# A change to a kernel

A Trainium2 kernel in Tile. Each change is traced through the code before it is run; then its result is given, and at the end why.

## The inputs

From the reference program:

~~~python
D_MODEL = 1024
BATCH = 1
SEQ = 512
DEPTH = 2
EPS = 1e-6
GLA_HEADS = 4
GLA_DK = 128
GLA_DV = 256
GLA_GATE_RANK = 16
GLA_GATE_TAU = 16.0
GLA_CHUNK = 64
GLA_PROJ = GLA_HEADS * (2 * GLA_DK + 2 * GLA_DV) + GLA_GATE_RANK
SWA_HEADS = 16
SWA_KV_HEADS = 4
SWA_GROUP = SWA_HEADS // SWA_KV_HEADS
SWA_HEAD_DIM = 64
SWA_WINDOW = 128
SWA_BLOCK = 128
ROT_DIM = SWA_HEAD_DIM // 4
ROPE_THETA = 500000.0
PEER_HEADS = 8
PEER_N_KEYS = 128
PEER_EXPERTS = PEER_N_KEYS * PEER_N_KEYS
PEER_TOPK = 16
PEER_QDIM = 256
PEER_BLOCK = 128
kernel_name = "yoco_gla_swa_sink_peer_block"
_drawn_inputs = setup_inputs
def setup_inputs(seed: int = 0) -> dict:
    key = jax.random.key(seed)
    ks = jax.random.split(key, 24)
    n_a = DEPTH // 2
    n_b = DEPTH - n_a
    D = D_MODEL
    f32 = jnp.float32
    def nrm(k, shape, scale):
        return jax.random.normal(k, shape, f32) * scale
    positions = (jax.random.randint(ks[2], (BATCH, 1), 0, 4096, dtype=jnp.int32)
                 + jnp.arange(SEQ, dtype=jnp.int32)[None, :])
    return {
        "x": nrm(ks[0], (BATCH, SEQ, D), 1.0),
        "c": nrm(ks[1], (BATCH, D), 1.0),
        "positions": positions,
        "mod_w": nrm(ks[3], (DEPTH, D, 6 * D), 0.5 * D ** -0.5),
        "mod_b": nrm(ks[4], (DEPTH, 6 * D), 0.02),
        "norm_g": 1.0 + nrm(ks[5], (DEPTH, 2, D), 0.02),
        "gla_w_in": nrm(ks[6], (n_a, D, GLA_PROJ), D ** -0.5),
        "gla_w_g2": nrm(ks[7], (n_a, GLA_GATE_RANK, GLA_HEADS * GLA_DK), GLA_GATE_RANK ** -0.5),
        "gla_b_g2": nrm(ks[8], (n_a, GLA_HEADS * GLA_DK), 0.1),
        "gla_norm_g": 1.0 + nrm(ks[9], (n_a, GLA_DV), 0.02),
        "gla_w_out": nrm(ks[10], (n_a, GLA_HEADS * GLA_DV, D), (GLA_HEADS * GLA_DV) ** -0.5),
        "kv_mod_w": nrm(ks[11], (D, 2 * D), 0.5 * D ** -0.5),
        "kv_mod_b": nrm(ks[12], (2 * D,), 0.02),
        "kv_norm_g": 1.0 + nrm(ks[13], (D,), 0.02),
        "kv_w": nrm(ks[14], (D, 2 * SWA_KV_HEADS * SWA_HEAD_DIM), D ** -0.5),
        "swa_w_q": nrm(ks[15], (n_b, D, SWA_HEADS * SWA_HEAD_DIM), D ** -0.5),
        "swa_sinks": nrm(ks[16], (n_b, SWA_HEADS), 0.5),
        "swa_w_out": nrm(ks[17], (n_b, SWA_HEADS * SWA_HEAD_DIM, D), (SWA_HEADS * SWA_HEAD_DIM) ** -0.5),
        "peer_w_q": nrm(ks[18], (DEPTH, D, PEER_HEADS * PEER_QDIM), D ** -0.5),
        "peer_subkeys": nrm(ks[19], (DEPTH, 2, PEER_N_KEYS, PEER_QDIM // 2), (PEER_QDIM // 2) ** -0.5),
        "peer_u": nrm(ks[20], (DEPTH, PEER_EXPERTS, D), D ** -0.5),
        "peer_v": nrm(ks[21], (DEPTH, PEER_EXPERTS, D), PEER_HEADS ** -0.5),
        "final_norm_g": 1.0 + nrm(ks[22], (D,), 0.02),
    }
def setup_inputs(seed=0):
    import zlib
    import numpy as np
    out = dict(_drawn_inputs(seed))
    spreads = {}
    factors = {'norm_g': 3.698,
     'gla_b_g2': 4.578,
     'gla_norm_g': 7.888,
     'kv_mod_b': 8.0,
     'kv_norm_g': 8.0,
     'swa_sinks': 64.0,
     'final_norm_g': 8.078}
    for name, (base, spread) in spreads.items():
        noise = np.random.default_rng([zlib.crc32(name.encode()), seed]).standard_normal(out[name].shape)
        drawn = base * np.exp(spread * noise) if base else spread * noise
        out[name] = __import__('jax').numpy.asarray(drawn.astype(out[name].dtype))
    for name, factor in factors.items():
        out[name] = (out[name] * factor).astype(out[name].dtype)
    return out
~~~

## The kernel

This version passes the check below. Parts that the changes do not touch are left out, as marked.

~~~python
import math
from contextlib import ExitStack, contextmanager
import concourse.bass as bass
import concourse.tile as tile
from concourse import mybir
from concourse.bass import ds, ts
from concourse.masks import make_identity
from concourse._compat import with_exitstack
F32 = mybir.dt.float32
F32R = mybir.dt.float32r
F16 = mybir.dt.float16
I32 = mybir.dt.int32
# ... lines 13 to 15 left out
AX = mybir.AxisListType
PSUM = bass.MemoryType.PSUM
P = 128
D = 1024
KT = 8
S = 512
NB = 4
EPS = 1e-6
HG = 4
DV = 256
CH = 64
NH = 8
NK = 128
TOPK = 16
NE = NK * NK
ROWS = [16, 8, 5, 4, 3, 2, 2, 2] + [1] * 8
NCAND = sum(ROWS)
STARTS = [sum(ROWS[:a]) for a in range(16)]
TD = 384
# ... lines 35 to 41 stand in the diff
def kernel_body(ctx, tc, x, c_col, pos, mod_w, mod_b, norm_g, w_in, w_gl, w_g2, b_g2, gla_ng, gla_wo,
                      kv_mod_w, kv_mod_b, kv_ng, kv_w, swa_wq, sinks, swa_wo, peer_wq, subk, peer_u, peer_v,
                      u_t, v_t, fin_g, out):
    nc = tc.nc
    const = ctx.enter_context(tc.tile_pool(name="const", bufs=1))
    mid = ctx.enter_context(tc.tile_pool(name="mid", bufs=1))
    dram = ctx.enter_context(tc.tile_pool(name="dram", bufs=1, space=bass.MemoryType.DRAM))
    psa = ctx.enter_context(tc.tile_pool(name="psa", bufs=1, space=PSUM))
    class Env:
        turn = 0
    marks = {}
    def prio(base):
        class _Prio:
            def __enter__(self):
                self.save = tc.cur_priority
                tc.cur_priority = marks.get(base, base)
            def __exit__(self, *a):
                marks[base] = tc.cur_priority
                tc.cur_priority = self.save
        return _Prio()
# ... lines 62 to 65 left out
    ident = const.tile([P, P], F32, tag="ident", name="ident")
# ... lines 67 to 69 left out
    epsb = const.tile([P, 1], F32, tag="epsb", name="epsb")
# ... lines 71 to 74 left out
    iob = const.tile([P, NK, TG], F16, tag="iob", name="iob")
    nc.gpsimd.iota(iob, [[1, NK], [0, TG]], base=0, channel_multiplier=0, allow_small_or_imprecise_dtypes=True)
# ... lines 77 to 83 left out
    grow = [dram.tile([1, D], F32, name=f"grow{l}", tag=f"grow{l}") for l in range(2)]
    xs = [dram.tile([P, D], F32, name=f"xs{b}", tag=f"xs{b}") for b in range(NB)]
    def ps_tile(env, kind):
        pool, tag, bufs = env.psum[kind]
        if not isinstance(tag, str):
            pool, tag, bufs = tag[env.turn % len(tag)]
            env.turn += 1
        return pool.tile([P, 512], F32, tag=tag, name=f"ps_{kind}", bufs=bufs)
    def stream_w(env, ap):
        pool, tag, n, bufs = env.w
        r = []
        for kt in range(0, KT, n):
            t = pool.tile([P, n, 512], F32, tag=tag, name="w", bufs=bufs)
            nc.sync.dma_start(t, ap[kt // 4, :, kt % 4:kt % 4 + n, :])
            r.append(t)
# ... lines 99 to 105 stand in the diff
                nc.vector.scalar_tensor_tensor(acc, w(kt), cs[:, kt:kt + 1], acc, op0=ALU.mult, op1=ALU.add)
            with tc.high_priority():
                col = ps_tile(env, "tr")
                for q in range(4):
                    nc.tensor.matmul(col[:, q:q + 1], acc[:, ts(q, P)], ones1, start=True, stop=True)
                nc.vector.tensor_tensor(r[:, ts(ch, 4)], col[:, 0:4], b_sb[:, ts(ch, 4)], op=ALU.add)
    def mod_scale(sc, g, name):
        a = const.tile([P, KT], F32, tag=name, name=name)
        nc.vector.scalar_tensor_tensor(a, sc, 1.0, g, op0=ALU.add, op1=ALU.mult)
        return a
    def rstd_of(env, src, n, scr):
        ss = env.small.tile([P, 1], F32, tag="ss", name="ss")
        nc.scalar.activation(scr, src, AF.Square, accum_out=ss)
        sd = env.small.tile([P, 1], F32, tag="sd", name="sd")
        nc.scalar.activation(sd, ss, AF.Sqrt, bias=epsb, scale=1.0 / n)
        r = env.small.tile([P, 1], F32, tag="rs", name="rs")
        nc.vector.reciprocal(r, sd)
        return r
# ... lines 124 to 130 stand in the diff
                nc.tensor.transpose(pt[:, ts(q, P)], xn[:, ts(half * 4 + q, P)], ident)
            for m, (A, B, hT) in enumerate(mods):
                for q in range(4):
                    kt = half * 4 + q
                    if m:
                        nc.vector.tensor_scalar(hT[:, kt, :], pt[:, ts(q, P)], A[:, kt:kt + 1], B[:, kt:kt + 1],
                                                op0=ALU.mult, op1=ALU.add)
                    else:
                        nc.scalar.activation(hT[:, kt, :], pt[:, ts(q, P)], AF.Identity, bias=B[:, kt:kt + 1],
                                             scale=A[:, kt:kt + 1])
    def transpose8(env, src, dst):
        for half in range(2):
            pt = ps_tile(env, "tr")
# ... lines 144 to 146 left out
    def bcast_half(env, col, half, dst):
        pt = ps_tile(env, "tr")
        for q in range(4):
            kt = half * 4 + q
            nc.tensor.matmul(pt[:, ts(q, P)], col[:, kt:kt + 1].to_broadcast([P, P]), ident, start=True, stop=True)
        nc.scalar.copy(dst, pt)
    def gated_add(env, X, half, y, gate):
        t = env.tmp.tile([P, 512], F32, tag=env.t2k, name="ga")
        nc.vector.tensor_tensor(t, y, gate, op=ALU.mult)
        nc.vector.tensor_tensor(X[:, ts(half, 512)], X[:, ts(half, 512)], t, op=ALU.add)
# ... lines 157 to 207 left out
        pool, n, bufs = env.w3
        for kt in range(0, KT, n):
# ... lines 210 to 220 left out
    def mm3(out, pairs):
        for i, p in enumerate(pairs):
            mm3k(out, i, *p)
    def gla(mod, mod_first, mod_more, finish):
        left = ExitStack()
        gq = left.enter_context(tc.tile_pool(name="gq", bufs=1, reuse_waits="tile"))
        def mm_tile():
            return ps_tile(env, "mm")
        qt = gq.tile([P, HG, S], F32, name="qt")
# ... lines 230 to 242 left out
        with tc.tile_pool(name="gla", bufs=1, reuse_waits="tile") as gp1, \
                tc.tile_pool(name="glaps", bufs=1, space=PSUM, reuse_waits="tile") as gps:
# ... lines 245 to 254 left out
                xn = gp1.tile([P, D], F32, tag="xn", name="xn")
# ... lines 256 to 258 left out
                    pt = ps_tile(env, "tr")
# ... lines 260 to 302 left out
                pl = ps_tile(env, "tr")
# ... lines 304 to 308 left out
            for h in range(HG):
# ... lines 310 to 325 left out
                pt = ps_tile(env, "tr")
# ... lines 327 to 329 left out
            for ch in range(2, 6):
# ... lines 331 to 333 left out
                        mm3k(pvs[b], kt, hHg[:, kt, ts(b, P)], hLg[:, kt, ts(b, P)], wh, wl)
                for b, pv in enumerate(pvs):
                    if ch < 4:
                        nc.scalar.copy(V[:, b, ts(ch - 2, 512)], pv)
                    else:
                        nc.scalar.activation(SG[:, b, ts(ch - 4, 512)], pv, AF.Silu)
            mod_more()
# ... lines 341 to 357 stand in the diff
                    nc.vector.copy_predicated(sc, mask, psc[:, :P])
                    for i in range(2):
                        lo = b * P + i * CH
                        hs = slice(i * CH, (i + 1) * CH)
                        nc.tensor.matmul(po[hs, :], sc[hs, hs], V[hs, b, ts(h, DV)], start=True, stop=False)
                        nc.tensor.matmul(po[hs, :], qt[:, h, lo:lo + CH], st[:, h, :], start=False, stop=True)
# ... lines 364 to 371 left out
                oT = g2.tile([P, KT, P], F32, name="oT")
                for half in range(2):
                    pt = ps_tile(env, "tr")
# ... lines 375 to 380 left out
                for ch in range(2):
                    w = stream_w(env, gla_wo[ch])
                    py = mm_tile()
# ... lines 384 to 403 left out
        nc.vector.tensor_tensor(eq, codes.unsqueeze(2).to_broadcast([P, 16, NH, TOPK]), k4, op=ALU.is_equal)
# ... lines 405 to 458 left out
        nc.vector.tensor_tensor(g, g, rs.unsqueeze(2).to_broadcast([P, NH, TOPK]), op=ALU.mult)
        return g, i1, i2
    def route_front(env, l, hT, rp):
        v16 = rp.tile([P, 16, TOPK], F32, tag="v16", name="v16")
        i16 = rp.tile([P, 16, TOPK], U32, tag="i16", name="i16")
        wpool, wtag, _, wbufs = env.w
        for ch in range(4):
            pq = ps_tile(env, "mm")
# ... lines 467 to 471 left out
            qq = env.big.tile([P, 512], F32, tag=env.qq, name="qq")
            nc.scalar.copy(qq, pq)
            psc = ps_tile(env, "sc")
            for q in range(4):
                nc.tensor.matmul(psc[:, ts(q, P)], qq[:, ts(q, P)], sk_sb[l][:, q % 2, :], start=True, stop=True)
            sc = env.tmp.tile([P, 512], F32, tag=env.t2k, name="scg", bufs=env.scb)
            nc.scalar.copy(sc, psc)
            topk16(rp, [(sc[:, ts(q, P)], v16[:, ch * 4 + q, :], i16[:, ch * 4 + q, :]) for q in range(4)], NK)
# ... lines 480 to 521 stand in the diff
                    nc.tensor.matmul(pm[:, t, :], o1[:, :, t], og[:, 1, :, t], start=False, stop=True)
                for e in range(2):
                    nc.scalar.mul(slot(2 * qt + e)[:, :, ts(t16, 16)],
                                  pm[:, :, ts(e, 16)].rearrange("p t i -> p i t"), 1.0 / GSC)
            def halves(own):
                if own:
                    return [da.tile([P, KT, P], F32R, tag=t, name=t) for t in ("UH", "UL")]
                return [dp.tile([P, D], F32R, tag=t, name=t).rearrange("p (k t) -> p k t", t=P) for t in ("VH", "VL")]
# ... lines 530 to 539 stand in the diff
                if i < NA:
                    src = ahead[:, i, :]
                else:
                    src = g
                    act(i, g)
                v = da.tile([P, D], F32, tag="uv", name="v", bufs=3)
                nc.sync.dma_start(v, v_t[l, i])
                VH, VL = (t.rearrange("p k t -> p (k t)") for t in halves(i < NA and i % 2))
# ... lines 548 to 551 left out
                split_rows(g, WH, WL)
                return VH, VL, WH, WL
            def stage2(i, VH, VL, WH, WL):
                for b in range(NBD):
                    for a, vv in ((WH, VH), (WH, VL), (WL, VH)):
                        for h in range(2):
# ... lines 558 to 568 stand in the diff
                q = i // 32
# ... lines 570 to 576 stand in the diff
                nxt = stage1(i + 1) if i + 1 < NK else None
# ... lines 578 to 594 stand in the diff
        transpose8(env, hT.rearrange("p k t -> p (k t)"), ht.rearrange("p (k t) -> p k t", t=P))
        for h in range(2):
            gt = env.tmp.tile([P, 512], F32, tag=env.t2k, name="gt")
            bcast_half(env, gcol, h, gt)
            nc.sync.dma_start(grow[l][:, ts(h, 512)], gt[0:1, :])
        return ht
    def gather_sel(env, l, hT, rp):
        g, i1, i2 = route_front(env, l, hT, rp)
        nc.vector.scalar_tensor_tensor(i2, i1, float(NK), i2, op0=ALU.mult, op1=ALU.add)
        if l:
            nc.vector.tensor_scalar_add(i2, i2, float(l * NE))
        ei = mid.tile([P, NH * TOPK], I32, tag="ei", name="ei")
        nc.vector.tensor_copy(ei, i2)
        gk = mid.tile([P, NH * TOPK], F32, tag="gk", name="gk")
        nc.vector.tensor_copy(gk, g.rearrange("p h k -> p (h k)"))
        return ei, gk
    def gather_back(l, at, ht, ei, gk):
# ... lines 612 to 617 left out
            return gb.tile([P, D], F32, tag="gw", name=name, bufs=4)
# ... lines 619 to 640 left out
        X = row("gx")
        nc.sync.dma_start(X, xs[0])
        nc.vector.tensor_tensor(y, y, gt, op=ALU.mult)
        nc.vector.tensor_tensor(y, y, X, op=ALU.add)
        if l == 0:
            nc.sync.dma_start(xs[0], y)
        else:
            fg, o = row("gfg"), row("gfo")
            nc.sync.dma_start(fg, fin_g.partition_broadcast(P))
            genv.small = gb
# ... lines 651 to 663 stand in the diff
        nc.scalar.copy(V_out, pk[:, 256:])
        rope(env, kk[:, :256], 4, b)
        pt = ps_tile(env, "tr")
        for i in range(2):
            nc.tensor.transpose(pt[:, ts(i, P)], kk[:, ts(i, P)], ident)
        nc.scalar.copy(KT_out, pt[:, :256].rearrange("p (i t) -> p i t", i=2))
    def swa_core(env, b, kp, Q, kv, oT):
        mts = [b - 1, b] if b else [b]
        W = len(mts) * P
        lo = 2 * P - W
        qT = env.big.tile([P, 4, P], F32, tag=env.qt, name="qTs", bufs=env.qtb)
        pt = ps_tile(env, "tr")
# ... lines 676 to 723 stand in the diff
        nc.sync.dma_start(X0, xs[0])
        hT = gp.tile([P, KT, P], F32, tag="gB", name="hTk")
        hTq = gp.tile([P, KT, P], F32, tag="gD", name="hTq")
        modulate_T(env, X0, (Ak, Bk, hT), (A, B, hTq))
        w = stream_w(env, kv_w)
        pk = ps_tile(env, "mm")
        for kt in range(KT):
            nc.tensor.matmul(pk, hT[:, kt, :], w(kt), start=kt == 0, stop=kt == KT - 1)
        kv_finish(env, 0, pk, K0, V0)
        Q = gp.tile([P, D], F32, tag="gC", name="Qg")
        for ch in range(2):
            w = stream_w(env, swa_wq[ch])
            pq = ps_tile(env, "mm")
# ... lines 737 to 740 left out
        oT = gp.tile([P, KT, P], F32, tag="gD", name="oTg")
        for kp in range(2):
            swa_core(env, 0, kp, Q[:, ts(kp, 512)], lambda mt: (K0, V0), oT)
        for ch in range(2):
            gt = gp.tile([P, 512], F32, tag="gate", name="gt1")
            bcast_half(env, mod[:, 16:24], ch, gt)
            w = stream_w(env, swa_wo[ch])
            py = ps_tile(env, "mm")
            for kt in range(KT):
                nc.tensor.matmul(py, oT[:, kt, :], w(kt), start=kt == 0, stop=kt == KT - 1)
            gated_add(env, X0, ch, py, gt)
        nc.sync.dma_start(xs[0], X0)
        return X0
    def peer_h(env, b, X, A, B, hT):
# ... lines 755 to 797 stand in the diff
                for b, pq in enumerate(project(hq, swa_wq[kp])):
                    Q.append(sp.tile([P, 512], F32, tag="Q", name="Q", bufs=3))
                    nc.scalar.copy(Q[b], pq)
                    rope(env, Q[b], 8, b + 1)
# ... lines 802 to 821 stand in the diff
    msk = const.tile([P, 2 * P], F32, tag="msk", name="msk")
    nc.gpsimd.memset(msk, 0.0)
    nc.gpsimd.affine_select(out=msk[:, 0:P], in_=msk[:, 0:P], compare_op=ALU.is_gt, fill=-1.0e30, base=0,
                            pattern=[[1, P]], channel_multiplier=-1)
    nc.gpsimd.affine_select(out=msk[:, P:], in_=msk[:, P:], compare_op=ALU.is_ge, fill=-1.0e30, base=0,
                            pattern=[[-1, P]], channel_multiplier=1)
# ... lines 828 to 836 stand in the diff
    K0 = mid.tile([P, 2, P], F32, tag="K0", name="K0")
    V0 = mid.tile([P, 256], F32, tag="V0", name="V0")
    sk_sb = [cload(subk[l], [P, 2, NK], f"sk{l}") for l in range(2)]
    penv = Env()
    penv.psum = {"tr": (psa, "pa", 1)}
    pro = tc.tile_pool(name="pro", bufs=1, side="right", reuse_waits="tile")
    pp = pro.__enter__()
    penv.tmp, penv.t2k = pp, "gacc"
    penv.w = (pp, "gw", 2, 3)
    cols = {}
# ... lines 847 to 858 left out
    gs = []
    def fin0(env, pool, b, xt):
        nc.sync.dma_start(xs[b], xt)
        hT = pool.tile([P, KT, P], F32, tag="hTd", name="hTd", bufs=2)
        renv = Env()
        renv.psum, renv.tmp, renv.t2k, renv.big, renv.qq, renv.w = env.rpsum, pool, "rsc", pool, "qq", (pool, "w", 2, 3)
        renv.scb = 4
        if b == 0:
            ht = gather_front(env, pool, 0, xt, hT, m0[:, 40:48], cols["A2"], m0[:, 24:32])
            with prio(R0):
                gs.append((ht, *gather_sel(renv, 0, hT, pool)))
        else:
            peer_h(env, b, xt, cols["A2"], m0[:, 24:32], hT)
            with prio(R0):
                route_block(renv, 0, b, hT, pool)
    R0, D0, SW, R1, D1, GG = (i * 1_000_000 for i in (1, 2, 3, 4, 5, 100))
# ... lines 875 to 892 stand in the diff
        return [pool.tile([P, D], F32, tag=f"XD{b}", name="XD") for b in range(NBD)]
    yctx = ExitStack()
    with prio(D0):
        Y, at = dense(0, yctx.enter_context(ypool()), D0 + 500_000)
# ... lines 897 to 926 stand in the diff
    def chunks(w):
        n = w.shape[1] // 512
        return np.ascontiguousarray(w.reshape(2, 4, P, n, 512).transpose(3, 0, 2, 1, 4))
    def col(v):
        return np.ascontiguousarray(np.moveaxis(v.reshape(v.shape[:-1] + (-1, P)), -1, 0))
    perm = []
    for base in (0, 8):
# ... lines 934 to 968 left out
def kernel(**inputs):
# ... lines 970 to 973 left out
    for name, a in layouts(inputs).items():
        arrays[f"in_{name}"] = a
        args.append(nc.dram_tensor(f"in_{name}", a.shape, mybir.dt.from_np(a.dtype), kind="ExternalInput").ap())
    args.append(nc.dram_tensor("out_0", (S, D), F32, kind="ExternalOutput").ap())
# ... lines 978 to 981 left out
~~~

## The check

Each version is built for the chip and then run in the instruction-level simulator with its race detector on. The run must end, and the outputs must be finite and agree with the reference within bounds. A version can fail by a data race, a semaphore race, a deadlock, NaN or inf, wrong values, a read of memory that it has not written, or a refusal by the build. The simulator fills memory that was never written with NaN and refuses most reads of bytes that still belong to an earlier tile. Tile gives a tile its slot at its first write; tiles of one tag take their slots in the order in which the code first writes them, while other ready work may be reordered; a deadlock over slots is found when the kernel is built.

## Change 1, to the kernel above

~~~diff
--- before.py
+++ after.py
@@ -35,7 +35,8 @@
 NBD = 3
 TG = 16
 OB = 2
-NA = 16
+NA = 12
+AHEAD = 4
 GSC = 2.0 ** 14
 PACE = [[1.0] * 16 + [2.25] * 16 + [2.9] * 64 + [3.5] * 32, [1.0] * 16 + [2.0] * 16 + [2.3] * 64 + [2.7] * 32]
 @with_exitstack
@@ -99,7 +100,7 @@
         return lambda kt: r[kt // n][:, kt % n, :]
     def gemv(env, w_ap, ch0, nchunk, b_sb, r):
         for ch in range(ch0, ch0 + nchunk):
-            acc = env.tmp.tile([P, 512], F32, tag=env.t2k, name="gacc", bufs=2)
+            acc = env.tmp.tile([P, 512], F32, tag="gacc", name="gacc", bufs=2)
             w = stream_w(env, w_ap[ch])
             nc.vector.tensor_scalar_mul(acc, w(0), cs[:, 0:1])
             for kt in range(1, KT):
@@ -124,7 +125,7 @@
     def modulate_T(env, X, *mods):
         xn = env.big.tile([P, D], F32, tag=env.xn, name="xn")
         r = rstd_of(env, X, D, xn)
-        nc.vector.tensor_scalar_mul(xn, X, r)
+        nc.scalar.mul(xn, X, r)
         for half in range(2):
             pt = ps_tile(env, "tr")
             for q in range(4):
@@ -341,17 +342,19 @@
         with tc.tile_pool(name="gla2", bufs=1, reuse_waits="tile") as g2, \
                 tc.tile_pool(name="glaps2", bufs=1, space=PSUM, reuse_waits="tile") as gps:
             env = Env()
-            env.psum = {"tr": (gps, "tr", 1), "mm": (gps, "mm", 2)}
+            env.psum = {"tr": (gps, "tr", 1), "mm": (gps, "mm", 2), "po": (gps, "po", 1)}
             env.rpsum = {"mm": (gps, "rA", 1), "sc": (gps, "rT", 1), "tr": (psa, "pm", 1)}
             env.tmp, env.t2k, env.small, env.big, env.xn = g2, "t2k", g2, g2, "O"
             env.w = (g2, "wo", 2, 3)
+            for k in ("mm", "po", "tr"):
+                ps_tile(env, k)
             gate = g2.tile([P, D], F32, tag="gate", name="gate")
             for half in range(2):
                 bcast_half(env, mod[:, 16:24], half, gate[:, ts(half, 512)])
             for b in range(NB):
                 O = g2.tile([P, D], F32, name="O")
                 for h in range(HG):
-                    po = gps.tile([P, DV], F32, tag="po", name="po")
+                    po = ps_tile(env, "po")[:, :DV]
                     psc = mm_tile()
                     nc.tensor.matmul(psc[:, :P], kt_[:, h, ts(b, P)], qt[:, h, ts(b, P)], start=True, stop=True)
                     sc = scT[h % 2]
@@ -480,42 +483,44 @@
         return route(rp, v16, i16)
     def route_block(env, l, b, hT, rp):
         g, i1, i2 = route_front(env, l, hT, rp)
-        sl = ts(b - 1, P)
+        e = b - 1
         pt = ps_tile(env, "tr")
         for q, t in enumerate((i1, i2, g.rearrange("p h k -> p (h k)"))):
             nc.tensor.transpose(pt[:, ts(q, P)], t, ident)
-        nc.scalar.copy(i1T[:, sl], pt[:, 0:P])
-        nc.scalar.copy(i2T[:, sl], pt[:, P:2 * P])
+        nc.scalar.copy(i1T[e], pt[:, 0:P])
+        nc.scalar.copy(i2T[e], pt[:, P:2 * P])
         gT = rp.tile([P, P], F32, tag="gT", name="gT")
         nc.scalar.mul(gT, pt[:, 2 * P:3 * P], GSC)
-        nc.vector.tensor_copy(ghl[:, 0, sl], gT)
-        nc.vector.tensor_tensor(ghl[:, 1, sl], gT, ghl[:, 0, sl], op=ALU.subtract)
+        nc.scalar.copy(ghl[e][:, 0, :], gT)
+        nc.vector.tensor_tensor(ghl[e][:, 1, :], gT, ghl[e][:, 0, :], op=ALU.subtract)
     def dense(l, yps, obase):
         Y = []
         first = []
         with tc.tile_pool(name="dna", bufs=1, reuse_waits="tile") as da, \
+                tc.tile_pool(name="dno", bufs=1, reuse_waits="tile") as do_, \
+                tc.tile_pool(name="dns", bufs=1, reuse_waits="tile") as ds_, \
                 tc.tile_pool(name="dnb", bufs=1, reuse_waits="tile") as dp, \
-                tc.tile_pool(name="dns", bufs=1, reuse_waits="tile") as ds_:
-            slots = [(ds_ if i else da).tile([P, 16, TD], F32, tag=f"wg{i}", name=f"wg{i}") for i in range(4)]
+                tc.tile_pool(name="dnw", bufs=1, reuse_waits="tile") as dw:
+            slots = [(dw if i == 3 else ds_ if i else da).tile([P, 16, TD], F32, tag=f"wg{i}", name=f"wg{i}")
+                     for i in range(4)]
             ahead = slots[0]
             def slot(m):
                 return slots[(1, 2, 3, 0)[m % 4]]
-            def group(qt, t16):
+            def group(qt, t16, base=obase):
                 if qt == 0:
-                    pm = yps.tile([P, 16, 32], F32, tag=f"y{t16 % 3}{t16 // 3 % 2}", name="pm0")
+                    pm = yps.tile([P, 16, 32], F32, tag=f"y{t16 % (3 if t16 < 16 else 6)}", name="pm0")
                 else:
                     pm = psa.tile([P, 16, 32], F32, tag="pm", name="pmb")
-                s16 = ts(t16, 16)
-                o1s = []
-                with prio(obase):
-                    o2 = dp.tile([P, 32, 16], F16, tag="o2", name="o2")
+                e, s16 = t16 // 8, ts(t16 % 8, 16)
+                with prio(base):
+                    o2 = do_.tile([P, 32, 16], F16, tag="o2", name="o2")
                     nc.vector.tensor_tensor(o2, iob[:, ts(qt, 32), :],
-                                            i2T[:, s16].unsqueeze(1).to_broadcast([P, 32, 16]), op=ALU.is_equal)
-                    og = dp.tile([P, 2, 32, 16], F16, tag="og", name="og", bufs=OB)
+                                            i2T[e][:, s16].unsqueeze(1).to_broadcast([P, 32, 16]), op=ALU.is_equal)
+                    og = do_.tile([P, 2, 32, 16], F16, tag="og", name="og", bufs=OB)
                     nc.vector.tensor_tensor(og, o2.unsqueeze(1).to_broadcast([P, 2, 32, 16]),
-                                            ghl[:, :, s16].unsqueeze(2).to_broadcast([P, 2, 32, 16]), op=ALU.mult)
-                    o1 = dp.tile([P, NK, 16], F16, tag="o1", name="o1", bufs=OB)
-                    nc.vector.tensor_tensor(o1, iob, i1T[:, s16].unsqueeze(1).to_broadcast([P, NK, 16]),
+                                            ghl[e][:, :, s16].unsqueeze(2).to_broadcast([P, 2, 32, 16]), op=ALU.mult)
+                    o1 = do_.tile([P, NK, 16], F16, tag="o1", name="o1", bufs=OB)
+                    nc.vector.tensor_tensor(o1, iob, i1T[e][:, s16].unsqueeze(1).to_broadcast([P, NK, 16]),
                                             op=ALU.is_equal)
                 for t in range(16):
                     nc.tensor.matmul(pm[:, t, :], o1[:, :, t], og[:, 0, :, t], start=True, stop=False)
@@ -530,10 +535,13 @@
             def act(i, out):
                 u = da.tile([P, KT, P], F32, tag="uv", name="u", bufs=3)
                 nc.sync.dma_start(u, u_t[l, i])
-                UH, UL = halves(True)
+                UH, UL = halves(i % 2 == 0 or not AHEAD <= i < NA)
                 split_rows(u, UH, UL)
                 pa = psa.tile([P, 512], F32, tag="pa", name="pa")
-                mm3(pa[:, :TD], [(UH[:, kt, :], UL[:, kt, :], hH[:, kt, :], hL[:, kt, :]) for kt in range(KT)])
+                for n, (uu, hh) in enumerate(((UH, hH), (UH, hL), (UL, hH))):
+                    for kt in range(KT):
+                        nc.tensor.matmul(pa[:, :TD], uu[:, kt, :], hh[:, kt, :], start=n + kt == 0,
+                                         stop=n == 2 and kt == KT - 1)
                 nc.scalar.activation(out, pa[:, :TD], AF.Gelu)
             def stage1(i):
                 g = dp.tile([P, TD], F32, tag="g", name="g")
@@ -558,11 +566,11 @@
                             nc.tensor.matmul(Y[b][h], a[:, ts(b, P)], vv[:, ts(h, 512)],
                                              start=i == 0 and a is WH and vv is VH,
                                              stop=i == NK - 1 and a is WL)
+            for t in range(TD // 16):
+                group(0, t, tc.cur_priority)
             for i in range(NA):
                 act(i, ahead[:, i, :])
-            for t in range(TD // 16):
-                group(0, t)
-            Y += [[yps.tile([P, 512], F32, tag=f"y{b}{h}", name="Y") for h in range(2)] for b in range(NBD)]
+            Y += [[yps.tile([P, 512], F32, tag=f"y{2 * b + h}", name="Y") for h in range(2)] for b in range(NBD)]
             cur = stage1(0)
             done = 0
             for i in range(NK):
@@ -570,7 +578,7 @@
                 if i % 32 == 0:
                     done = 0
                 if q < 3:
-                    want = (i - 15) * 24 // 16 if q == 0 else (i % 32 + 1) * 24 // 32
+                    want = (i - NA + 1) * 24 // (32 - NA) if q == 0 else (i % 32 + 1) * 24 // 32
                     while done < want:
                         group(q + 1, done)
                         done += 1
@@ -578,17 +586,20 @@
                 stage2(i, *cur)
                 cur = nxt
         return Y, first
-    def dense_end(fp, Y, gcol, X):
+    def dense_end(fp, l, Y, X, after):
         gate = fp.tile([P, D], F32, tag="gate", name="gate")
-        env = Env()
-        env.psum = {"tr": (psa, "pa", 1)}
-        env.tmp, env.t2k = fp, "t2k"
-        for h in range(2):
-            bcast_half(env, gcol, h, gate[:, ts(h, 512)])
+        nc.sync.dma_start(gate, grow[l].partition_broadcast(P))
         for b in range(NBD):
             nc.sync.dma_start(X[b], xs[b + 1])
+        env = Env()
+        env.tmp, env.t2k = fp, "t2k"
+        for b in range(NBD):
             for h in range(2):
                 gated_add(env, X[b], h, Y[b][h], gate[:, ts(h, 512)])
+            after(b)
+    def preload_sqrt(pool):
+        t = pool.tile([P, 1], F32, tag="pre", name="pre")
+        nc.scalar.activation(t, epsb, AF.Sqrt)
     def gather_front(env, rp, l, X, hT, gcol, A, B):
         modulate_T(env, X, (A, B, hT))
         ht = mid.tile([P, D], F32, tag="gY", name="htg")
@@ -651,13 +662,6 @@
             r = rstd_of(genv, y, D, o)
             nc.vector.scalar_tensor_tensor(o, y, r, fg, op0=ALU.mult, op1=ALU.mult)
             nc.sync.dma_start(out[ts(0, P), :], o)
-    def final(env, X, b):
-        fg = env.big.tile([P, D], F32, tag=env.fg, name="fg", bufs=env.fgb)
-        nc.sync.dma_start(fg, fin_g.partition_broadcast(P))
-        o = env.big.tile([P, D], F32, tag=env.xn, name="fo")
-        r = rstd_of(env, X, D, o)
-        nc.vector.scalar_tensor_tensor(o, X, r, fg, op0=ALU.mult, op1=ALU.mult)
-        nc.sync.dma_start(out[ts(b, P), :], o)
     def kv_finish(env, b, pk, KT_out, V_out):
         kk = env.tmp.tile([P, 512], F32, tag=env.t2k, name="kk")
         nc.scalar.copy(kk[:, :256], pk[:, :256])
@@ -676,48 +680,45 @@
         for q in range(4):
             nc.tensor.transpose(pt[:, ts(q, P)], Q[:, ts(q, P)], ident)
         nc.scalar.copy(qT, pt.rearrange("p (k t) -> p k t", t=P))
-        SC = env.big.tile([P, 4, 2, W], F32, tag=env.sc, name="SC", bufs=env.scs)
         nt = 512 // W
-        for tp in range(4 // nt):
-            for i in range(2):
+        for i in range(2):
+            SC = env.big.tile([P, 4, W], F32, tag=env.sc, name="SC", bufs=env.scs)
+            for tp in range(4 // nt):
                 pp = ps_tile(env, "pp")
                 for e in range(nt):
                     for mi, mt in enumerate(mts):
                         nc.tensor.matmul(pp[:, e * W + mi * P:e * W + (mi + 1) * P],
                                          qT[ts(i, 64), nt * tp + e, :], kv(mt)[0][ts(i, 64), kp, :],
                                          start=True, stop=True)
-                nc.vector.scalar_tensor_tensor(SC[:, ts(tp, nt), i, :], pp.rearrange("p (e m) -> p e m", e=nt),
+                nc.vector.scalar_tensor_tensor(SC[:, ts(tp, nt), :], pp.rearrange("p (e m) -> p e m", e=nt),
                                                64 ** -0.5, msk[:, lo:].unsqueeze(1).to_broadcast([P, nt, W]),
                                                op0=ALU.mult, op1=ALU.add)
-        S8 = SC.rearrange("p t i m -> p (t i) m")
-        sk8 = snk[:, ts(kp, 8)]
-        mx = env.small.tile([P, 8], F32, tag="mx", name="mx", bufs=env.scs)
-        nc.vector.tensor_reduce(mx, S8, AX.X, ALU.max)
-        nc.vector.tensor_tensor(mx, mx, sk8, op=ALU.max)
-        es = env.small.tile([P, 8], F32, tag="es", name="es", bufs=env.scs)
-        nc.vector.tensor_tensor(es, sk8, mx, op=ALU.subtract)
-        nc.scalar.activation(es, es, AF.Exp)
-        nm = env.small.tile([P, 8], F32, tag="nm", name="nm", bufs=env.scs)
-        nc.vector.tensor_scalar_mul(nm, mx, -1.0)
-        den = env.small.tile([P, 8], F32, tag="den", name="den", bufs=env.scs)
-        for h in range(8):
-            nc.scalar.activation(S8[:, h, :], S8[:, h, :], AF.Exp, bias=nm[:, h:h + 1], accum_out=den[:, h:h + 1])
-        nc.vector.tensor_tensor(den, den, es, op=ALU.add)
-        nc.vector.reciprocal(den, den)
-        nc.vector.tensor_tensor(S8, S8, den.unsqueeze(2).to_broadcast([P, 8, W]), op=ALU.mult)
-        pT = env.big.tile([P, 2, len(mts), 512], F32, tag=env.pT, name="pT", bufs=env.scs)
-        for i in range(2):
+            sk = snk.rearrange("p (k t i) -> p k i t", t=4, i=2)[:, kp, i, :]
+            mx = env.small.tile([P, 4], F32, tag="mx", name="mx", bufs=env.scs)
+            nc.vector.tensor_reduce(mx, SC, AX.X, ALU.max)
+            nc.vector.tensor_tensor(mx, mx, sk, op=ALU.max)
+            es = env.small.tile([P, 4], F32, tag="es", name="es", bufs=env.scs)
+            nc.vector.tensor_tensor(es, sk, mx, op=ALU.subtract)
+            nc.scalar.activation(es, es, AF.Exp)
+            nm = env.small.tile([P, 4], F32, tag="nm", name="nm", bufs=env.scs)
+            nc.vector.tensor_scalar_mul(nm, mx, -1.0)
+            den = env.small.tile([P, 4], F32, tag="den", name="den", bufs=env.scs)
+            for h in range(4):
+                nc.scalar.activation(SC[:, h, :], SC[:, h, :], AF.Exp, bias=nm[:, h:h + 1], accum_out=den[:, h:h + 1])
+            nc.vector.tensor_tensor(den, den, es, op=ALU.add)
+            nc.vector.reciprocal(den, den)
+            nc.vector.tensor_tensor(SC, SC, den.unsqueeze(2).to_broadcast([P, 4, W]), op=ALU.mult)
+            pT = env.big.tile([P, len(mts), 512], F32, tag=env.pT, name="pT", bufs=env.scs)
             for mi in range(len(mts)):
                 pt = ps_tile(env, "tr")
                 for j in range(4):
-                    nc.tensor.transpose(pt[:, ts(j, P)], SC[:, j, i, ts(mi, P)], ident)
-                nc.scalar.copy(pT[:, i, mi, :], pt)
-        po = ps_tile(env, "po")
-        for i in range(2):
+                    nc.tensor.transpose(pt[:, ts(j, P)], SC[:, j, ts(mi, P)], ident)
+                nc.scalar.copy(pT[:, mi, :], pt)
+            po = ps_tile(env, "po")
             for mi, mt in enumerate(mts):
-                nc.tensor.matmul(po[ts(i, 64), :], kv(mt)[1][:, ts(kp * 2 + i, 64)], pT[:, i, mi, :],
+                nc.tensor.matmul(po[ts(i, 64), :], kv(mt)[1][:, ts(kp * 2 + i, 64)], pT[:, mi, :],
                                  start=mi == 0, stop=mi == len(mts) - 1)
-        nc.scalar.copy(oT[:, ts(kp, 4), :], po.rearrange("p (k t) -> p k t", t=P))
+            nc.scalar.copy(oT[ts(i, 64), ts(kp, 4), :], po[ts(i, 64), :].rearrange("p (k t) -> p k t", t=P))
     def g_attn(gp, mod, Ak, Bk, A, B):
         env = genv
         X0 = gp.tile([P, D], F32, tag="gX", name="X0")
@@ -755,43 +756,66 @@
         modulate_T(env, X, (A, B, hT))
         split_rows(hT, hH[:, :, ts(b - 1, P)], hL[:, :, ts(b - 1, P)])
         return hT
-    def swa_d(mod, Ak, Bk, A, B, A4, B4, XD, rbase):
-        with tc.tile_pool(name="sd", bufs=1, reuse_waits="tile") as sp, \
-                tc.tile_pool(name="sr", bufs=1, side="right", reuse_waits="tile") as sr, \
-                tc.tile_pool(name="sdps", bufs=1, space=PSUM, reuse_waits="tile") as sps:
+    def swa_d(Y, yctx, mod, Ak, Bk, A, B, A4, B4, rbase):
+        with ExitStack() as stack, tc.tile_pool(name="sd", bufs=1, reuse_waits="tile") as sp, \
+                tc.tile_pool(name="sr", bufs=1, side="right", reuse_waits="tile") as sr:
             env = Env()
-            env.psum = {"mm": (sps, "mm", 3), "po": (sps, "rA", 1),
-                        "tr": (None, ((sps, "tr", 1), (sps, "rT", 1)), None),
-                        "pp": (None, ((psa, "pa", 1), (psa, "pm", 1)), None)}
             env.tmp, env.t2k, env.small, env.big = sp, "t2k", sp, sp
-            env.xn, env.qt, env.sc, env.pT, env.qtb, env.scs = "xn", "qT", "SC", "pT", 3, 2
+            env.xn, env.qt, env.sc, env.pT, env.qtb, env.scs = "xn", "qT", "SC", "pT", 3, 4
+            KD = [sp.tile([P, 2, P], F32, tag=f"KD{b}", name="KD") for b in range(NBD)]
+            VD = [sp.tile([P, 256], F32, tag=f"VD{b}", name="VD") for b in range(NBD)]
+            def h4k(name):
+                return sp.tile([P, KT, P], F32, tag="h4k", name=name, bufs=6)
+            for tag, n, bufs in (("Q", 512, 3), ("qT", 512, 3), ("SC", 1024, 4), ("pT", 1024, 4)):
+                sp.tile([P, n], F32, tag=tag, name=tag, bufs=bufs)
+            XD = xd_tiles(sp)
+            hk = [h4k("hTk") for _ in range(NBD)]
+            hq = [h4k("hTq") for _ in range(NBD)]
+            env.psum = {"tr": (psa, "pa", 1)}
+            preload_sqrt(sp)
+            dense_end(sp, 0, Y, XD, lambda b: modulate_T(env, XD[b], (Ak, Bk, hk[b]), (A, B, hq[b])))
+            yctx.close()
+            sps = stack.enter_context(tc.tile_pool(name="sdps", bufs=1, space=PSUM, reuse_waits="tile"))
+            env.psum = {f"m{b}": (sps, f"m{b}", 1) for b in range(NBD)}
+            env.psum["pp"] = (None, ((psa, "pa", 1), (psa, "pm", 1)), None)
+            late = {"tr": (sps, "tr", 1), "po": env.psum["m1"], "mm": env.psum["m0"]}
             env.w = (sp, "w", 2, 3)
             renv = Env()
-            renv.psum = {"mm": (sps, "rA", 1), "sc": (sps, "rT", 1), "tr": (psa, "pm", 1)}
+            renv.psum = {"mm": (sps, "rA", 1), "sc": (sps, "rT", 1), "tr": env.psum["m2"]}
             renv.tmp, renv.t2k, renv.big, renv.qq, renv.scb = sr, "rsc", sr, "qq", 2
             renv.w = (sr, "w", 2, 3)
-            KD = [sp.tile([P, 2, P], F32, tag=f"KD{b}", name="KD") for b in range(NBD)]
-            VD = [sp.tile([P, 256], F32, tag=f"VD{b}", name="VD") for b in range(NBD)]
+            for k in ("m0", "m1", "m2"):
+                ps_tile(env, k)
+            env.psum |= late
+            ps_tile(env, "tr")
+            env.psum |= {"tr": (None, ((sps, "tr", 1), (sps, "rT", 1)), None), "po": (sps, "rA", 1)}
             def kv(mt):
                 return (K0, V0) if mt == 0 else (KD[mt - 1], VD[mt - 1])
-            def h4k(name):
-                return sp.tile([P, KT, P], F32, tag="h4k", name=name, bufs=6)
             def project(hTs, ap):
                 w = stream_w(env, ap)
-                pqs = [ps_tile(env, "mm") for _ in range(NBD)]
+                pqs = [ps_tile(env, f"m{b}") for b in range(NBD)]
                 for kt in range(KT):
                     for b in range(NBD):
                         nc.tensor.matmul(pqs[b], hTs[b][:, kt, :], w(kt), start=kt == 0, stop=kt == KT - 1)
                 return pqs
-            hk = [h4k("hTk") for _ in range(NBD)]
-            hq = [h4k("hTq") for _ in range(NBD)]
-            for b in range(NBD):
-                modulate_T(env, XD[b], (Ak, Bk, hk[b]), (A, B, hq[b]))
             for b, pk in enumerate(project(hk, kv_w)):
                 kv_finish(env, b + 1, pk, KD[b], VD[b])
-            gate = sp.tile([P, D], F32, tag="gate", name="gate")
+            gate = sp.tile([P, D], F32, tag="gate", name="gate1")
             for h in range(2):
                 bcast_half(env, mod[:, 16:24], h, gate[:, ts(h, 512)])
+            def finish(b):
+                for ch in range(2):
+                    w = stream_w(env, swa_wo[ch])
+                    py = ps_tile(env, "mm")
+                    for kt in range(KT):
+                        nc.tensor.matmul(py, oT[b - 1][:, kt, :], w(kt), start=kt == 0, stop=kt == KT - 1)
+                    gated_add(env, XD[b - 1], ch, py, gate[:, ts(ch, 512)])
+                nc.sync.dma_start(xs[b], XD[b - 1])
+                hT = h4k("hTd")
+                env.psum["tr"] = env.psum["m0"]
+                peer_h(env, b, XD[b - 1], A4, B4, hT)
+                with prio(rbase):
+                    route_block(renv, 1, b, hT, sr)
             oT = []
             for kp in range(2):
                 Q = []
@@ -802,20 +826,11 @@
                 for b in range(NBD):
                     if kp == 0:
                         oT.append(h4k("oTs"))
+                    if kp:
+                        env.psum |= late
                     swa_core(env, b + 1, kp, Q[b], kv, oT[b])
-            env.psum["tr"] = (sps, "tr", 1)
-            for b in range(1, NB):
-                for ch in range(2):
-                    w = stream_w(env, swa_wo[ch])
-                    py = ps_tile(env, "mm")
-                    for kt in range(KT):
-                        nc.tensor.matmul(py, oT[b - 1][:, kt, :], w(kt), start=kt == 0, stop=kt == KT - 1)
-                    gated_add(env, XD[b - 1], ch, py, gate[:, ts(ch, 512)])
-                nc.sync.dma_start(xs[b], XD[b - 1])
-                hT = h4k("hTd")
-                peer_h(env, b, XD[b - 1], A4, B4, hT)
-                with prio(rbase):
-                    route_block(renv, 1, b, hT, sr)
+                    if kp:
+                        finish(b + 1)
     co, sn = rope_tables()
     snk = const.tile([P, 16], F32, tag="snk", name="snk")
     nc.sync.dma_start(snk, sinks.partition_broadcast(P))
@@ -828,9 +843,9 @@
     m0 = const.tile([P, 48], F32, tag="m0", name="m0")
     m1 = const.tile([P, 48], F32, tag="m1", name="m1")
     mk = const.tile([P, 16], F32, tag="mk", name="mk")
-    i1T = mid.tile([P, TD], F16, tag="i1T", name="i1T")
-    i2T = mid.tile([P, TD], F16, tag="i2T", name="i2T")
-    ghl = mid.tile([P, 2, TD], F16, tag="ghl", name="ghl")
+    i1T = [mid.tile([P, P], F16, tag=f"i1T{b}", name="i1T") for b in range(NBD)]
+    i2T = [mid.tile([P, P], F16, tag=f"i2T{b}", name="i2T") for b in range(NBD)]
+    ghl = [mid.tile([P, 2, P], F16, tag=f"ghl{b}", name="ghl") for b in range(NBD)]
     hH = mid.tile([P, KT, TD], F32R, tag="hH", name="hH")
     hL = mid.tile([P, KT, TD], F32R, tag="hL", name="hL")
     a0 = mid.tile([P, NH * TOPK], F32, tag="a0", name="a0")
@@ -875,18 +890,13 @@
     G1 = D0 - 500_000
     gla(m0, mod_first, mod_more, fin0)
     pro.__exit__(None, None, None)
-    A2, Ak, A3, A4 = (cols[k] for k in ("A2", "Ak", "A3", "A4"))
+    Ak, A3, A4 = (cols[k] for k in ("Ak", "A3", "A4"))
     gb = ctx.enter_context(tc.tile_pool(name="gb", bufs=1, side="right", reuse_waits="tile"))
     genv = Env()
     genv.psum = {k: (psa, "pm", 1) for k in ("tr", "mm", "pp", "po", "sc")}
     genv.scs = 1
-    genv.xn, genv.qt, genv.sc, genv.pT, genv.qq = "gA", "gB", "gA", "gB", "gA"
+    genv.xn, genv.qt, genv.sc, genv.pT, genv.qq = "gA", "gB", "gA", "gate", "gA"
     genv.w, genv.qtb, genv.scb = (gb, "gw", 2, 4), 1, 1
-    @contextmanager
-    def g_pool():
-        with tc.tile_pool(name="gf", bufs=1, side="right", reuse_waits="tile") as gf:
-            genv.tmp, genv.t2k, genv.small, genv.big = gf, "t2k", gf, gf
-            yield gf
     def ypool():
         return tc.tile_pool(name="dnps", bufs=1, space=PSUM, reuse_waits="tile")
     def xd_tiles(pool):
@@ -897,30 +907,36 @@
     with prio(GG):
         gather_back(0, at, *gs[0])
     with prio(G1):
-        with tc.tile_pool(name="fill", bufs=1, side="right", reuse_waits="tile") as fill:
-            fill.tile([P, 16, TD], F32, tag="fill", name="fill")
-            with g_pool() as gf:
-                X0 = g_attn(gf, m1, Ak, mk[:, 0:8], A3, m1[:, 0:8])
-                hT = gf.tile([P, KT, P], F32, tag="gB", name="hTg")
-                ht = gather_front(genv, gf, 1, X0, hT, m1[:, 40:48], A4, m1[:, 24:32])
-                gs.append((ht, *gather_sel(genv, 1, hT, gf)))
-    with prio(SW), tc.tile_pool(name="xd", bufs=1, reuse_waits="tile") as xd:
-        XD = xd_tiles(xd)
-        with tc.tile_pool(name="fe", bufs=1, reuse_waits="tile") as fe:
-            dense_end(fe, Y, m0[:, 40:48], XD)
-        yctx.close()
-        swa_d(m1, Ak, mk[:, 0:8], A3, m1[:, 0:8], A4, m1[:, 24:32], XD, R1)
+        with tc.tile_pool(name="fill", bufs=1, reuse_waits="tile") as fill, \
+                tc.tile_pool(name="gf", bufs=1, reuse_waits="tile") as gf:
+            fill.tile([P, 57 * 256], F32, tag="fill", name="fill")
+            genv.tmp, genv.t2k, genv.small, genv.big = gf, "t2k", gf, gf
+            X0 = g_attn(gf, m1, Ak, mk[:, 0:8], A3, m1[:, 0:8])
+            hT = gf.tile([P, KT, P], F32, tag="gB", name="hTg")
+            ht = gather_front(genv, gf, 1, X0, hT, m1[:, 40:48], A4, m1[:, 24:32])
+            gs.append((ht, *gather_sel(genv, 1, hT, gf)))
+    with prio(SW):
+        swa_d(Y, yctx, m1, Ak, mk[:, 0:8], A3, m1[:, 0:8], A4, m1[:, 24:32], R1)
     with prio(D1):
         Y, at = dense(1, ctx.enter_context(ypool()), D1 + 500_000)
         with prio(GG):
             gather_back(1, at, *gs[1])
         with tc.tile_pool(name="fe", bufs=1, reuse_waits="tile") as fe:
             XD = xd_tiles(fe)
-            dense_end(fe, Y, m1[:, 40:48], XD)
+            fg = fe.tile([P, D], F32, tag="fg", name="fg")
+            nc.sync.dma_start(fg, fin_g.partition_broadcast(P))
             env = Env()
-            env.small, env.big, env.xn, env.fg, env.fgb = fe, fe, "fo", "fg", 1
-            for b in range(NBD):
-                final(env, XD[b], b + 1)
+            env.small = fe
+            def final(b):
+                o = fe.tile([P, D], F32, tag="fo", name="fo", bufs=2)
+                r = rstd_of(env, XD[b], D, o)
+                for h in range(2):
+                    half = ts(h, 512)
+                    nc.vector.scalar_tensor_tensor(o[:, half], XD[b][:, half], r, fg[:, half], op0=ALU.mult,
+                                                   op1=ALU.mult)
+                    nc.sync.dma_start(out[ts(b + 1, P), half], o[:, half])
+            preload_sqrt(fe)
+            dense_end(fe, 1, Y, XD, final)
 def layouts(inp):
     import numpy as np
     a = {k: np.asarray(v) for k, v in inp.items()}
~~~

### Trace

1. Hunks in order.
 - Constants: `NA` 16 to 12, `AHEAD = 4`.
 - `gemv`: accumulator tag becomes the literal "gacc".
 - `modulate_T`: scaling moves to `nc.scalar.mul(xn, X, r)`.
 - gla2: `po` goes through `ps_tile`; three unwritten tiles fix the bank order mm, po, tr.
 - `route_block`: `i1T`, `i2T`, `ghl` become lists by block; one copy moves to ScalarE.
 - `dense`: new pools `do_`, `ds_`, `dw`; pm tags y0 to y5; groups of quarter 0 precede the acts; U halves may use VH/VL; matmul order in `act`; new `want`.
 - `dense_end`: gate read from `grow[l]`, callback `after`; `preload_sqrt` is new.
 - `swa_core`: SC, pT, po, mx, es, nm, den per half `i`.
 - `swa_d`: XD, sdps banks m0 to m2, `finish` inside the kp=1 loop.
 - Tail: genv.pT "gate"; fill and gf on the left; final by halves.

2. Ahead rows. `ahead = slots[0]` has 16 rows, of which acts 0 to 11 fill 12. Could a group overwrite rows not yet consumed? `slot` maps m=0,1,2,3 to wg1, wg2, wg3, wg0. `group(1, ...)` writes m=2 and m=3, so wg0 is hit. `want = (i - NA + 1) * 24 // (32 - NA)`: at i=0 it is -264//20, negative; at i=11 it is 0; at i=12 it is 24//20 = 1; at i=31 it is 480//20 = 24. `stage1(11)`, the last reader of `ahead`, is issued at i=10. The first overwrite is at i=12 in program order, and Tile records the WAR. Middle trip i=64 to 95: group(3) writes m=6,7 into wg3 and wg0, which held i=32 to 63; `stage1(63)` was at i=62. All 24 groups are complete at i=31, when `stage1(32)` follows. This holds.

3. Token groups. `e, s16 = t16 // 8, ts(t16 % 8, 16)`: t16=0 gives block 0, columns 0:16; t16=13 gives block 1, 80:96; t16=23 gives block 2, 112:128. `i1T[e]` is [P,128] and `ghl[e]` is [P,2,128], so indices fit. The writer `e = b - 1` with b=1,2,3 fills all three. In `route_block` the high part is written by ScalarE and then read by VectorE for the subtraction; Tile inserts that wait. The mask and product shapes still match.

4. PSUM tags in dense. t16=0 to 15 use y0 to y2; t16=16 to 23 use y4, y5, y0, y1, y2, y3, y4, y5. The Y tiles use `y{2 * b + h}`, y0 to y5. That is six banks plus pa and pm, eight in all. Each pm tile [P,16,32] is 512 fp32, one bank. All quarter-0 groups precede Y in code, so tag order is consistent and Y waits for their evacuation. Each `pm[:, t, :]` pair finishes before the next column range opens, so a later start flag clears no sum that still has an addition to come.

5. `act` halves. i=0..3 use UH/UL; i=5,7,9,11 use VH/VL; i=4,6,8,10 and i≥12 use UH/UL. `stage1` uses UH/UL for odd i<12, otherwise VH/VL. VH is [P, D] viewed as `p k t`, 1024 elements, the same shape as u. Could an act and a stage want each other's slot? All twelve ahead acts come before `stage1(0)` in code, and each act's last use is its own matmul, so none of these twelve waits for a stage's slot. The matmul triple is hi·hi, hi·lo, lo·hi; start only at n=0, kt=0 and stop at n=2, kt=7. The sum has the same terms.

6. `swa_core`. W=256: `nt`=2, tp=0,1, SC is [P,4,256] = 1024, matching the reservation; pT is [P,2,512] = 1024. The old row order was t*2+i; the sinks view `p (k t i) -> p k i t` at [kp, i] gives kp*8+2t+i, the same heads. po for i=1 writes partitions 64:128 only, and the copy reads only `po[ts(i, 64), :]`. The Trainium skill's PSUM page says a first matmul clears bits over the quadrants it writes; quadrants 2 and 3 are exactly those used. No unwritten half is read.

7. genv in b=0. W=128, so SC is [P,4,128] under gA, with one buffer. qT in gB must now survive i=1 while pT of i=0 exists; pT was moved to "gate", 2 KiB, the size of `gt1`. In the single pm bank, pp is evacuated before pt, pt before po, and po before the next pp. That order is acyclic.

8. gf over the dense memory. da: 24+12+8 = 44 KiB; do_: o2 1, og 4, o1 8 = 13 KiB; total 57 KiB, equal to `57 * 256` floats. gf therefore begins at wg1 and wg2, last read by `stage1(95)`. Can gf's higher priority take them early? X0 needs xs[0] from `gather_back`; `gt1` is ready early, but its tag's earlier tiles are the pT ones. The reused addresses carry waits, and dense needs nothing from gf, so waiting cannot close a cycle. fill is never written, as in the passing kernel.

9. `dense_end`. Who writes `grow[l]`? `gather_front` writes both halves of `grow[l]` with m0[:,40:48] for l=0 and m1[:,40:48] for l=1, the same gate columns as the removed broadcasts. Both calls precede the readers in code. The source is [1, D], broadcast over partitions; how the builder shapes `partition_broadcast` on a [1, D] tile is not printed, and the hidden part of `gather_back` must read this row too.

10. `swa_d` banks. m0, m1, m2, tr, rA, rT make six, plus pa and pm. `late` gives tr, po=m1, mm=m0; `finish` sets tr to m0, and `env.psum |= late` resets it for the next b without altering `late`. The m{b} keys survive for kp=1's `project`. `yctx.close()` precedes the sdps pool, and the SBUF pools sit in another space. At b=0 of kp=1, the Q copies have freed m0 to m2. m2 then goes to `renv` only. Route work is low priority but holds nothing that its own predecessors need.

11. h4k: six buffers. hk and hq take six; the three oTs reuse hk after the kv projection; the three hTd reuse hq, whose last read is `project(hq, swa_wq[1])`, before the kp=1 block loop. `finish(b)` reads oT[b-1] after both kp passes have written it. The second "gate" tile follows the last `gated_add` of the first. This closes.

12. Small operands. `nc.scalar.mul(xn, X, r)` takes a [P,1] scale; the ScalarE page allows a per-partition pointer scale, and Tile waits for r. `preload_sqrt` reads the initialised `epsb`. `final` writes both halves of o and out. `A2` is still read through `cols`. SBUF growth in sp is a few small statistic buffers, since SC and pT stay at 16 KiB each and XD only moves. Whether other `gemv` callers add a "gacc" tag lies in omitted lines.

13. Weighing. No certain fault appears. The riskiest changed accesses are group(1) overwriting `ahead`, closed by `want` being at most 0 up to i=11, and gf reusing wg1/wg2, closed by the reuse waits. Residual risk sits in the broadcast shape, omitted space totals and slot order at build. The forecast is a pass.

Verdict before the run: it passes the check (chance of passing: 79 in 100).

### Result

The version passed the check.

## Why change 1 passed

A near version deadlocked:

~~~text
DeadlockException: Deadlock detected!
Tile w_17844 (needed by I-17845, InstDMACopy from kernel.py::98) is waiting for a slot of tag 'gw' of pool 'gb' (bufs=4); all of that tag's slots are held by w_17817, w_17819, w_17821, w_17823.
Tile pT_17699 (needed by I-17705, InstTensorCopy from kernel.py::718) is waiting for a slot of tag 'gB' of pool 'gf' (bufs=1); all of that tag's slots are held by qTs_17668.
Tile w_19250 (needed by I-19251, InstDMACopy from kernel.py::472) is waiting for a slot of tag 'w' (without tag= or offset=, a tile's tag is its name) of pool 'sr' (bufs=3); all of that tag's slots are held by w_19220, w_19230, w_19240.
[cut]
~~~

From that version to this one (the hunks that bear on the fault; 13 others are left out):

~~~diff
--- before.py
+++ after.py
@@ -683,5 +682,4 @@
         nc.scalar.copy(qT, pt.rearrange("p (k t) -> p k t", t=P))
         nt = 512 // W
-        po = ps_tile(env, "po")
         for i in range(2):
             SC = env.big.tile([P, 4, W], F32, tag=env.sc, name="SC", bufs=env.scs)
@@ -717,8 +715,9 @@
                     nc.tensor.transpose(pt[:, ts(j, P)], SC[:, j, ts(mi, P)], ident)
                 nc.scalar.copy(pT[:, mi, :], pt)
+            po = ps_tile(env, "po")
             for mi, mt in enumerate(mts):
                 nc.tensor.matmul(po[ts(i, 64), :], kv(mt)[1][:, ts(kp * 2 + i, 64)], pT[:, mi, :],
                                  start=mi == 0, stop=mi == len(mts) - 1)
-        nc.scalar.copy(oT[:, ts(kp, 4), :], po.rearrange("p (k t) -> p k t", t=P))
+            nc.scalar.copy(oT[ts(i, 64), ts(kp, 4), :], po[ts(i, 64), :].rearrange("p (k t) -> p k t", t=P))
     def g_attn(gp, mod, Ak, Bk, A, B):
         env = genv
@@ -892,11 +896,6 @@
     genv.psum = {k: (psa, "pm", 1) for k in ("tr", "mm", "pp", "po", "sc")}
     genv.scs = 1
-    genv.xn, genv.qt, genv.sc, genv.pT, genv.qq = "gA", "gB", "gA", "gB", "gA"
+    genv.xn, genv.qt, genv.sc, genv.pT, genv.qq = "gA", "gB", "gA", "gate", "gA"
     genv.w, genv.qtb, genv.scb = (gb, "gw", 2, 4), 1, 1
-    @contextmanager
-    def g_pool():
-        with tc.tile_pool(name="gf", bufs=1, side="right", reuse_waits="tile") as gf:
-            genv.tmp, genv.t2k, genv.small, genv.big = gf, "t2k", gf, gf
-            yield gf
     def ypool():
         return tc.tile_pool(name="dnps", bufs=1, space=PSUM, reuse_waits="tile")
~~~

The easiest place to break is block 0's attention, where every `genv` tag used in `swa_core` has one buffer. `swa_core` now makes one `pT` per half, while `qT` is still read by the score matmuls of half 1. The line that holds it is `genv.pT = "gate"` (inside the tuple assignment). With W = 128, `pT` is 2 KiB, the size of `gt1`.

The near version kept `pT` in "gB". Its message names the wait: `pT_17699` needs tag 'gB', held by `qTs_17668`. Read from the code, the copy into `pT` of half 0 cannot run, so `pt` keeps the single "pm" bank. Half 1's `pp` needs that bank before it can finish reading `qT`. The old kernel could share "gB" because both halves' scores were computed before `pT`.

The near version also took one `po` before the loop and copied it after both halves. That would hold "pm" from half 0's product across half 1's `pp`. The new per-half `po` and copy close this; the message does not name it, and its separate effect is not run.

The 'gw' and 'w' waits are likely consequences; their chain is not printed. The deciding rule comes from the task's slot rules and the message: a one-buffer tag cannot serve a new tile before the old one's last read.

On a chip. No chip run of this version is shown, and a pass in the simulator leaves that open.

The trace in hindsight. The forecast was right. Step 7 decided it: it put `pT` apart from `qT` and ordered pp, pt and po in the one "pm" bank. Its sizes recount correctly, as do 44 + 13 = 57 KiB in step 8 and `want` = 0, 1, 24 at i = 11, 12, 31 in step 2. One detail is false: step 1 lists `ds_` among the new pools, but the kernel before already had it (name "dns"); the change only moves it ahead of `dp` and puts `wg3` in the new `dw`. The verdict does not rest on this. Step 13, however, ranked `ahead` and the reuse of wg1/wg2 as riskiest and left out the "gB" sharing on which the near version stopped. The pass settles, for the checker, the doubts about `partition_broadcast` on a [1, D] tile, the omitted `gacc` callers, the space totals and the slot order at build. Steps 9, 12 and 13 left those to unprinted lines or builder behaviour.

To carry over. When a change splits one pass over several tiles into a loop per half, check each single-buffer tag for an input that later halves still read, and each single PSUM bank for a result held across the loop.
